# A change to a kernel

A Trainium2 kernel in raw Bass. Each change is traced through the code before it is run; then its result is given, and at the end why.

## The inputs

From the reference program:

~~~python
D_MODEL = 1024
BATCH = 1
SEQ = 128
DEPTH = 1
DEC_BATCH = 1
DEC_SEQ = 1024
PAST_LEN = 128
GRID_W = 64
EPS = 1e-6
NEG_INF = -1e30
N_BRANCH = 3
MIX_W = D_MODEL // 2
M_HEADS = 4
M_DH = MIX_W // M_HEADS
M_CHUNK = 128
C_GROUPS = 4
C_DG = MIX_W // C_GROUPS
C_CHUNK = 128
A_HEADS = 8
A_KV = 2
A_GROUP = A_HEADS // A_KV
A_DH = MIX_W // A_HEADS
A_KVW = A_KV * A_DH
WINDOW = 128
A_BLOCK = 128
ROPE_BASE = 10000.0
ROPE_AXIS = A_DH // 2
ROPE_FREQS = ROPE_AXIS // 2
N_KEYS = 128
N_EXPERTS = N_KEYS * N_KEYS
PEER_HEADS = 8
PEER_DK = 256
PEER_TOPK = 16
PEER_BLOCK = 128
IN_W = 7 * MIX_W + 4 * M_HEADS + 2 * A_KVW
kernel_name = 'hybrid_mlstm_gmlp_swa_peer_diffusion_step'
~~~

The reference program's inputs, by name, type and shape:

~~~text
x_prompt: float32 [1, 128, 1024]
x_sample: float32 [1, 1024, 1024]
cache_k: float32 [1, 1, 128, 2, 64]
cache_v: float32 [1, 1, 128, 2, 64]
state_C: float32 [1, 1, 2, 4, 128, 128]
state_n: float32 [1, 1, 2, 4, 128]
state_m: float32 [1, 1, 2, 4]
c: float32 [1, 1024]
c_ctx: float32 [1024]
w_ada: float32 [1, 1024, 6144]
b_ada: float32 [1, 6144]
g_norm1: float32 [1, 1024]
g_norm2: float32 [1, 1024]
w_in: float32 [1, 1024, 3856]
b_gates_m: float32 [1, 4, 4]
g_mlstm: float32 [1, 4, 128]
w_spatial: float32 [1, 4, 128, 128]
b_spatial: float32 [1, 4, 128]
sink: float32 [1, 8]
w_branch: float32 [1, 3, 512, 1024]
w_merge: float32 [1, 1024, 3072]
b_merge: float32 [1, 3072]
w_out: float32 [1, 1024, 1024]
w_peer_q: float32 [1, 1024, 2048]
peer_keys: float32 [1, 8, 2, 128, 128]
peer_u: float32 [1, 16384, 1024]
peer_v: float32 [1, 16384, 1024]
g_final: float32 [1024]
~~~

## The kernel

This version passes the check below. Parts that the changes do not touch are left out, as marked.

~~~python
from contextlib import ExitStack
import numpy as np
import concourse.bass as bass
from concourse import mybir
F32 = mybir.dt.float32
U32 = mybir.dt.uint32
ALU = mybir.AluOpType
ACT = mybir.ActivationFunctionType
AX_X = mybir.AxisListType.X
P = 128
D = 1024
DC = D // P
LAT = 8
TILES = 1 + LAT
EPS = 1e-6
MIX = D // 2
MH, MD = 4, 128
AH, AKV, AD = 8, 2, 64
IN_W = 7 * MIX + 4 * MH + 2 * AKV * AD
# ... lines 20 to 25 stand in the diff
class Steps:
    def __init__(self, eng, sem):
        self.eng, self.sem, self.base, self.n, self.i, self.per = eng, sem, 0, 0, None, 0
    def enter(self, i, per):
        self.base, self.n, self.i, self.per = self.base + self.n, 0, i, per
    def leave(self, turns):
        assert self.n == self.per, f"{self.sem}: {self.n} steps a turn, {self.per} said"
        self.base, self.n, self.i = self.base + self.per * turns, 0, None
# ... lines 34 to 36 left out
    def link(self, ins):
        ins.then_inc(self.sem, 1)
        self.n += 1
        self.eng.wait_ge(self.sem, self.value())
def is_first(t):
    return isinstance(t, int) and t == 0
def cols(ap, a, n):
    return ap[:, bass.ds(a, n)]
def row(ap, t):
    return ap[bass.ds(t, 1)].rearrange("a p n -> (a p) n")
def host_constants():
# ... lines 48 to 51 left out
    for axis in (pos // GRID_W, pos % GRID_W):
# ... lines 53 to 74 left out
    return {
# ... lines 76 to 78 left out
        "const_iota": np.tile(np.arange(TOPK, dtype=np.float32), (P, 1)),
# ... lines 80 to 83 left out
        sb = lambda n, s, d=F32: ctx.enter_context(nc.sbuf_tensor(n, s, d))
        sem = nc.alloc_semaphore
# ... lines 86 to 90 left out
        ps = [ctx.enter_context(nc.psum_tensor(f"mo_ps{u}", [P, 512], F32)) for u in range(2)]
        cond_in, bias_in, silu_done = sem("mo_cond_in"), sem("mo_bias_in"), sem("mo_silu_done")
        w_in_ = [sem(f"mo_w_in{u}") for u in range(2)]
        prod, mod_done, stored = sem("mo_prod"), sem("mo_mod_done"), sem("mo_stored")
        w_view = T["w_ada"][0].rearrange("(k p) n -> p k n", p=P)
        block = ctx.enter_context(nc.Block())
        @block.sync
        def _(sp):
            sp.dma_start(cond[:, 0, :], T["c_ctx"].rearrange("(k p) -> p k", p=P), allow_slow_non_contiguous=True).then_inc(cond_in, 16)
            sp.dma_start(cond[:, 1, :], T["c"][0].rearrange("(k p) -> p k", p=P), allow_slow_non_contiguous=True).then_inc(cond_in, 16)
            sp.dma_start(bias[:], T["b_ada"].to_broadcast([2, 6 * D])).then_inc(bias_in, 16)
            for u in range(2):
                sp.dma_start(wa[u][:], w_view[:, :, u * 512:u * 512 + 512]).then_inc(w_in_[u], 16)
            with sp.Fori(1, NB // 2) as i:
                for u in range(2):
                    sp.wait_ge(prod, 2 * i + u - 1)
                    sp.dma_start(wa[u][:], w_view[:, :, bass.ds((2 * i + u) * 512, 512)]).then_inc(w_in_[u], 16)
            sp.wait_ge(mod_done, NB)
            sp.dma_start(T["mod"], mod[:]).then_inc(stored, 16)
            sp.wait_ge(stored, 16)
        @block.scalar
        def _(act_eng):
            act_eng.wait_ge(cond_in, 32)
            nc.scalar.activation(act[:].rearrange("p k c -> p c k"), cond[:], ACT.Silu).then_inc(silu_done, 1)
        @block.tensor
        def _(pe):
            pe.wait_ge(silu_done, 1)
            def column_block(i, u, first):
                pe.wait_ge(w_in_[u], 16 * i + 16)
                if not first:
                    pe.wait_ge(mod_done, 2 * i + u - 1)
                for k in range(DC):
                    mm = nc.tensor.matmul(ps[u][0:2, :], act[:, k, :], wa[u][:, k, :], start=(k == 0), stop=(k == DC - 1))
                mm.then_inc(prod, 1)
            column_block(0, 0, True)
            column_block(0, 1, True)
            with pe.Fori(1, NB // 2) as i:
                for u in range(2):
                    column_block(i, u, False)
        @block.vector
        def _(dve):
            dve.wait_ge(bias_in, 16)
            with dve.Fori(0, NB // 2) as i:
                for u in range(2):
                    dve.wait_ge(prod, 2 * i + u + 1)
                    at = (2 * i + u) * 512
                    nc.vector.tensor_tensor(cols(mod, at, 512), ps[u][0:2, :], cols(bias, at, 512),
                                            ALU.add).then_inc(mod_done, 1)
# ... lines 139 to 143 left out
def project(nc, T, keep):
    with nc.cleanup_on_exit(), ExitStack() as ctx:
        sb = lambda n, s, d=F32: ctx.enter_context(nc.sbuf_tensor(n, s, d))
        sem = nc.alloc_semaphore
        bank = lambda n: ctx.enter_context(nc.psum_tensor(n, [P, 512], F32))
        ident, gates, kat, va = keep.ident, keep.gates, keep.kat, keep.va
# ... lines 150 to 172 left out
        ss = sb("pj_ss", [P, 8])
# ... lines 174 to 180 left out
        rows_in, small_in, rope_in, x_in = sem("pj_rows_in"), sem("pj_small_in"), sem("pj_rope_in"), sem("pj_x_in")
        rows2_in, half_set = sem("pj_rows2_in"), sem("pj_half_set")
        ws_t, ws_done = sem("pj_ws_t"), sem("pj_ws_done")
        ss_done, ms_done, rstd_done = sem("pj_ss_done"), sem("pj_ms_done"), sem("pj_rstd_done")
# ... lines 185 to 190 left out
        step = sem("pj_dve_step")
        block = ctx.enter_context(nc.Block())
        ZB = [(A0, 512, "d"), (A0 + 512, 256, "d"), (S0, 512, "a"), (U0, 512, "a"), (Q0, 512, "d"),
# ... lines 194 to 196 left out
        per = {"d": sum(b[2] == "d" for b in ZB), "a": sum(b[2] == "a" for b in ZB)}
# ... lines 198 to 282 left out
                def group(g, n, src, ready, value, rows=P):
                    pe.wait_ge(ready, value)
                    if not is_first(t) or g >= 2:
                        pe.wait_ge(t_out, t * NT + g - 1)
                    for a in range(n):
                        dst = ps_t[g % 2][0:rows, a * P:(a + 1) * P]
                        if rows < P:
                            tr = nc.tensor.matmul(dst, src(a), ident[:], start=True, stop=True)
                        else:
                            tr = nc.tensor.transpose(dst, src(a), ident[:])
                    tr.then_inc(t_done, 1)
# ... lines 294 to 416 left out
def mlstm(nc, T, keep):
    W = MD + 1
# ... lines 419 to 421 left out
    with nc.cleanup_on_exit(), ExitStack() as ctx:
        sb = lambda n, s, d=F32: ctx.enter_context(nc.sbuf_tensor(n, s, d))
        sem = nc.alloc_semaphore
        ident, gates, hd = keep.ident, keep.gates, keep.hd
# ... lines 426 to 452 left out
        ic = sb("ml_ic", [P, MH, W])
        tot = sb("ml_tot", [P, MH, W])
        den = sb("ml_den", [P, MH])
        cs = sb("ml_cs", [P, 2 * MH, P])
        ps = [ctx.enter_context(nc.psum_tensor(f"ml_ps{i}", [P, 512], F32)) for i in range(2)]
        ps_i, ps_l, ps_u = (ctx.enter_context(nc.psum_tensor(f"ml_ps_{n}", [P, 2, 512], F32)) for n in "ilu")
        banks = [ps_i[:, 0, :], ps_i[:, 1, :], ps_l[:, 0, :], ps_l[:, 1, :], ps_u[:, 0, :], ps_u[:, 1, :]]
        small_in, m0_in = sem("ml_small_in"), sem("ml_m0_in")
# ... lines 461 to 463 left out
        rows_t, rows_out, ones_set, zero_set = sem("ml_rows_t"), sem("ml_rows_out"), sem("ml_ones"), sem("ml_zero")
# ... lines 465 to 469 left out
        step = sem("ml_dve_step")
        block = ctx.enter_context(nc.Block())
        def order(eng, cell, between=None):
            for d in range(2):
                cell(d, 0, d, 0)
            if between is not None:
                between()
            with eng.Fori(0, LAT) as i:
                tiles = (i + 1, LAT - i)
                eng.to_reg(tiles[1])
                for d in range(2):
                    cell(2 * i + (2 + d), i + 1, d, tiles[d])
# ... lines 482 to 511 left out
        def _(pool):
            nc.gpsimd.memset(prev[:], 0.0).then_inc(zero_set, 1)
            for d in range(2):
                nc.gpsimd.memset(cn[d][:], 0.0).then_inc(zero_set, 1)
            for d in range(2):
                nc.gpsimd.memset(v1[d][:, :, MD:W], 1.0).then_inc(ones_set, 1)
# ... lines 518 to 747 left out
        sb = lambda n, s, d=F32: ctx.enter_context(nc.sbuf_tensor(n, s, d))
        sem = nc.alloc_semaphore
        bank = lambda n: ctx.enter_context(nc.psum_tensor(n, [P, 512], F32))
        ident, kat, va, hd = keep.ident, keep.kat, keep.va, keep.hd
# ... lines 752 to 771 left out
        ms = sb("at_ms", [P, MH])
# ... lines 773 to 779 left out
        small_in, ckt_t, ckt_out, half_set = (sem(f"at_{n}") for n in ("small_in", "ckt_t", "ckt_out", "half_set"))
        tile_in = [sem(f"at_tile_in{u}") for u in range(2)]
        s_done, top_done, pr_done, pt_t, pt_done, o_done = (sem(f"at_{n}") for n in ("s", "top", "pr", "pt_t", "pt", "o"))
        diff_done, es_done, ya_done, ym_done = (sem(f"at_{n}") for n in ("diff", "es", "ya", "ym"))
        ms_done, rstd_done, y_t, y_out, stored = (sem(f"at_{n}") for n in ("ms", "rstd", "y_t", "y_out", "stored"))
        step = sem("at_dve_step")
        block = ctx.enter_context(nc.Block())
        SCALE = AD ** -0.5
        def order(eng, tile):
            tile(0, 1, 0)
            with eng.Fori(0, LAT // 2) as i:
                for u in range(2):
                    tile(2 * i + (1 + u), u, i + u)
# ... lines 793 to 798 left out
            def load(t, u, n):
                if not isinstance(t, int) or t >= 2:
                    sp.wait_ge(ya_done, t - 1)
                    sp.wait_ge(ym_done, t - 1)
                sp.dma_start(qat[u][:], row(T["qat"], t)).then_inc(tile_in[u], 16)
                sp.dma_start(og[u][:], row(T["og"], t)).then_inc(tile_in[u], 16)
                if is_first(t):
                    sp.dma_start(win[u][:, 0:P], row(T["const_window"], 3)[:, 2 * P:3 * P]).then_inc(tile_in[u], 16)
                else:
                    sp.dma_start(win[u][:], row(T["const_window"], t - 1)).then_inc(tile_in[u], 16)
# ... lines 809 to 823 left out
        def _(pool):
            nc.gpsimd.memset(half[:], -0.5).then_inc(half_set, 1)
            pool.wait_ge(half_set, 1)
            def tile(t, u, n):
                pool.wait_ge(ms_done, t + 1)
                nc.gpsimd.tensor_tensor(rstd[:], ms[:], half[:], ALU.pow).then_inc(rstd_done, 1)
            order(pool, tile)
# ... lines 831 to 960 left out
def pairs(eng, tile):
    tile(0, 1, 0)
    with eng.Fori(0, LAT // 2) as i:
        for u in range(2):
            tile(2 * i + (1 + u), u, i + u)
def merge(nc, T, keep):
    NBR = 3
    NJ = 2 * NBR
    with nc.cleanup_on_exit(), ExitStack() as ctx:
        sb = lambda n, s, d=F32: ctx.enter_context(nc.sbuf_tensor(n, s, d))
        sem = nc.alloc_semaphore
        bank = lambda n: ctx.enter_context(nc.psum_tensor(n, [P, 512], F32))
        ident = keep.ident
# ... lines 974 to 987 left out
        tile_in = [sem(f"mg_tile_in{u}") for u in range(2)]
        g_done, p_done, sum_done, gate_done, prod_done = (sem(f"mg_{n}") for n in ("g", "p", "sum", "gate", "prod"))
        m_t, m_out, stored = (sem(f"mg_{n}") for n in ("m_t", "m_out", "stored"))
        step = sem("mg_dve_step")
        block = ctx.enter_context(nc.Block())
        @block.sync
        def _(sp):
            def load(t, u, n):
                if not isinstance(t, int) or t >= 2:
                    sp.wait_ge(p_done, NJ * (t - 1))
                sp.dma_start(ht[u][:].rearrange("p k n -> p (k n)"), row(T["ht"], t)).then_inc(tile_in[u], 16)
                flat = yt[u][:].rearrange("p b k n -> p b (k n)")
                sp.dma_start(flat[:, 0, :], row(T["yt"], t)[:, 0:MIX]).then_inc(tile_in[u], 16)
                sp.dma_start(flat[:, 1, :], row(T["yct"], t)).then_inc(tile_in[u], 16)
                sp.dma_start(flat[:, 2, :], row(T["yt"], t)[:, MIX:]).then_inc(tile_in[u], 16)
# ... lines 1003 to 1022 left out
        def _(pe):
# ... lines 1024 to 1031 left out
            def tile(t, u, n):
                pe.wait_ge(tile_in[u], 64 * n + 64)
                for j in range(NJ):
# ... lines 1035 to 1046 left out
                    for k in range(4):
                        mm = nc.tensor.matmul(ps_p[j % 2][:], yt[u][:, br, k, :], wb[:, br, k, half * 512:(half + 1) * 512], start=(k == 0), stop=(k == 3))
# ... lines 1049 to 1054 left out
        def _(act):
# ... lines 1056 to 1061 left out
            def tile(t, u, n):
                for j in range(NJ):
                    act.wait_ge(sum_done, NJ * t + j + 1)
                    if not is_first(t) or j >= 2:
                        act.wait_ge(prod_done, NJ * t + j - 1)
                    nc.scalar.activation(gate[j % 2][:], gsum[j % 2][:], ACT.Sigmoid).then_inc(gate_done, 1)
                    if j == 0 and not is_first(t):
                        out(t - 1)
# ... lines 1070 to 1072 left out
        def _(dve):
# ... lines 1074 to 1097 left out
            tile(0, 1, 0)
            with dve.Fori(0, LAT // 2) as i:
                s_.enter(i, 2 * (NJ - 2))
                for u in range(2):
# ... lines 1102 to 1108 stand in the diff
        bank = lambda n: ctx.enter_context(nc.psum_tensor(n, [P, 512], F32))
        ident = keep.ident
        wo = sb("rt_wo", [P, DC, D])
        wq = sb("rt_wq", [P, DC, HP * P])
        keyt = sb("rt_keyt", [P, HP, P])
        gate1, scale2, shift2, gain2 = (sb(f"rt_{n}", [P, D]) for n in ("gate1", "scale2", "shift2", "gain2"))
# ... lines 1115 to 1117 left out
        h2 = sb("rt_h2", [P, D])
        sq = sb("rt_sq", [P, D])
        h2t = sb("rt_h2t", [P, DC, P])
        qt = sb("rt_qt", [P, HP, P])
# ... lines 1122 to 1154 stand in the diff
            sp.dma_start(wo[:], T["w_out"][0].rearrange("(k p) n -> p k n", p=P)).then_inc(wo_in, 16)
            for dst, c in ((gate1, 2), (scale2, 4), (shift2, 3)):
# ... lines 1157 to 1182 stand in the diff
            nc.gpsimd.memset(half[:], -0.5).then_inc(half_set, 1)
            pool.dma_start(mt[:].rearrange("p k n -> p (k n)"), row(T["mt"], 0)).then_inc(mt_in, 16)
            pool.dma_start(x[:], T["x_prompt"][0]).then_inc(x_in, 16)
            pool.wait_ge(half_set, 1)
            def rsqrt(t):
                pool.wait_ge(ms_done, t + 1)
                nc.gpsimd.tensor_tensor(ss[:, 2:3], ss[:, 1:2], half[:], ALU.pow).then_inc(rstd_done, 1)
# ... lines 1190 to 1199 left out
        def _(pe):
# ... lines 1201 to 1208 left out
            def project_out(t):
# ... lines 1210 to 1212 left out
                for b in range(2):
                    if not is_first(t):
                        pe.wait_ge(x1_done, 2 * t + b - 1)
                    for k in range(DC):
                        mm = nc.tensor.matmul(ps_y[b][:], mt[:, k, :], wo[:, k, b * 512:(b + 1) * 512], start=(k == 0), stop=(k == DC - 1))
                    mm.then_inc(y_done, 1)
            def queries(t):
# ... lines 1220 to 1227 left out
                def query(b):
                    if not is_first(t) or b >= 2:
                        pe.wait_ge(qt_done, 4 * t + b - 1)
                    for a in range(4):
                        for k in range(DC):
                            mm = nc.tensor.matmul(ps_q[b % 2][:, a * P:(a + 1) * P], wq[:, k, (4 * b + a) * P:(4 * b + a + 1) * P],
                                                  h2t[:, k, :], start=(k == 0), stop=(k == DC - 1))
                    mm.then_inc(q_done, 1)
                def score(b):
# ... lines 1237 to 1239 left out
                    for a in range(4):
                        mm = nc.tensor.matmul(ps_s[b % 2][:, a * P:(a + 1) * P], qt[:, 4 * b + a, :], keyt[:, 4 * b + a, :], start=True, stop=True)
# ... lines 1242 to 1257 left out
        def _(act):
# ... lines 1259 to 1261 left out
            def square(t):
                act.wait_ge(x1_done, 2 * t + 2)
                nc.scalar.activation(sq[:], x1[:], ACT.Square, accum_out=ss[:, 0:1]).then_inc(ss_done, 1)
            def outs(t):
                for b in range(2):
# ... lines 1267 to 1269 left out
                    nc.scalar.copy(h2t[:, 4 * b:4 * b + 4, :].rearrange("p a n -> p (a n)"), ps_x[b][:]).then_inc(h2t_done, 1)
                def query(b):
                    act.wait_ge(q_done, 4 * t + b + 1)
                    if is_first(t):
                        act.wait_ge(key_t, 4)
                    else:
                        act.wait_ge(s_done, 4 * (t - 1) + b + 1)
                    nc.scalar.copy(qt[:, 4 * b:4 * b + 4, :].rearrange("p a n -> p (a n)"), ps_q[b % 2][:]).then_inc(qt_done, 1)
# ... lines 1278 to 1292 stand in the diff
            with act.Fori(0, LAT - 1) as i:
                square(i + 2)
                outs(i + 1)
            outs(LAT)
# ... lines 1297 to 1304 stand in the diff
                    dve.wait_ge(ss_done, t)
                dve.wait_ge(x_in, 16 * t + 16)
                for b in range(2):
                    half_ = slice(b * 512, (b + 1) * 512)
                    dve.wait_ge(y_done, 2 * t + b + 1)
                    s_.link(nc.vector.tensor_tensor(x1[:, half_], ps_y[b][:], gate1[:, half_], ALU.mult))
                    nc.vector.tensor_tensor(x1[:, half_], x1[:, half_], x[:, half_], ALU.add).then_inc(x1_done, 1)
                dve.wait_ge(ss_done, t + 1)
                nc.vector.tensor_scalar(ss[:, 1:2], ss[:, 0:1], 1.0 / D, EPS, ALU.mult, ALU.add).then_inc(ms_done, 1)
                dve.wait_ge(rstd_done, t + 1)
                if not is_first(t):
                    dve.wait_ge(h2_t, 2 * t)
# ... lines 1317 to 1403 stand in the diff
        acc = [sb(f"ex_acc{a}", [P, D]) for a in range(2)]
# ... lines 1405 to 1484 stand in the diff
                    for k in range(R):
                        dve.wait_ge(u_in[k], 16 * q + 16)
                        nc.vector.scalar_tensor_tensor(out=ring_u[:, k, :], in0=ring_u[:, k, :], scalar=1.0, in1=h2[u][:], op0=ALU.mult, op1=ALU.mult,
                                                       accum_out=cols(dots, g * R + k, 1)).then_inc(used_u, 1)
                dve.wait_ge(used_u, (t + 1) * PICKS + R)
                if not is_first(t):
# ... lines 1491 to 1508 stand in the diff
                nc.vector.tensor_scalar(ss[:, 1:2], ss[:, 0:1], 1.0 / D, EPS, ALU.mult, ALU.add).then_inc(ms_done, 1)
                dve.wait_ge(root_done, t + 1)
                s_.link(nc.vector.reciprocal(ss[:, 3:4], ss[:, 2:3]))
                s_.link(nc.vector.scalar_tensor_tensor(out=ss[:, 4:5], in0=ss[:, 3:4], scalar=ss[:, 1:2], in1=ss[:, 3:4], op0=ALU.mult, op1=ALU.mult))
                s_.link(nc.vector.tensor_scalar(ss[:, 4:5], ss[:, 4:5], -0.5, 1.5, ALU.mult, ALU.add))
                s_.link(nc.vector.tensor_tensor(ss[:, 4:5], ss[:, 4:5], ss[:, 3:4], ALU.mult))
# ... lines 1515 to 1536 stand in the diff
    with ExitStack() as ctx:
        keep.ident = ctx.enter_context(nc.sbuf_tensor("ident", [P, P], F32))
        with ExitStack() as mixer:
            keep.gates = mixer.enter_context(nc.sbuf_tensor("gates", [P, TILES, 16], F32))
            keep.kat = mixer.enter_context(nc.sbuf_tensor("kat", [AD, AKV, (TILES + 1) * P], F32))
            keep.va = mixer.enter_context(nc.sbuf_tensor("va", [P, TILES + 1, P], F32))
            project(nc, T, keep)
            keep.hd = mixer.enter_context(nc.sbuf_tensor("hd", [P, 2, TILES * MIX], F32))
# ... lines 1545 to 1554 left out
def kernel(**inputs):
# ... lines 1556 to 1558 left out
    arrays, ins, outs = {}, {}, {}
    given = {name: np.ascontiguousarray(inputs[name]) for name in _INS}
    for name, a in {**given, **host_constants()}.items():
        arrays[f"in_{name}"] = a
        ins[name] = nc.dram_tensor(f"in_{name}", a.shape, mybir.dt.from_np(a.dtype), kind="ExternalInput").ap()
    for name, shape in _OUTS:
        outs[name] = nc.dram_tensor(f"out_{name}", shape, F32, kind="ExternalOutput").ap()
# ... lines 1566 to 1568 left out
~~~

## The check

Each version is built for the chip and then run in the instruction-level simulator with its race detector on. The run must end, and the outputs must be finite and agree with the reference within bounds. A version can fail by a data race, a semaphore race, a deadlock, NaN or inf, wrong values, a read of memory that it has not written, or a refusal by the build. The simulator fills memory that was never written with NaN and refuses most reads of bytes that still belong to an earlier tile. The race detector takes semaphore waits and drains, with what follows from them, as order. Queue order serves between TensorE's matmuls and transposes, except in the row-tile case below; on another engine it does not order a compute instruction's write after an earlier compute instruction's read, whatever the distance. It also counts as data races, when nothing orders them, two engines on one PSUM bank and 32-partition quadrant, reads included; two matmuls from different row tiles of one tiling mode into one bank and quadrant; and two Pool instructions in which different Q7 cores both read or both write the same 16 partitions, the cores being counted from each operand's start partition. A wait on an engine's compute instruction covers its earlier compute instructions. Most reads of SBUF or PSUM bytes last written under another tensor's name are refused, padding included.

## Change 1, to the kernel above

~~~diff
--- before.py
+++ after.py
@@ -20,6 +20,7 @@
 NEXP = 16384
 PH, TOPK = 8, 16
 PICKS = PH * TOPK
+HP = 2 * PH
 GRID_W = 64
 NEG = -1e30
 BIG = -3.0e38
@@ -1102,7 +1103,6 @@
                     tile(2 * i + (1 + u), u, i + u)
             s_.leave(LAT // 2)
 def route(nc, T, keep):
-    HP = 2 * PH
     with nc.cleanup_on_exit(), ExitStack() as ctx:
         sb = lambda n, s, d=F32: ctx.enter_context(nc.sbuf_tensor(n, s, d))
         sem = nc.alloc_semaphore
@@ -1122,33 +1122,16 @@
         sc = sb("rt_sc", [P, HP, P])
         ss = sb("rt_ss", [P, 3])
         half = sb("rt_half", [P, 1])
-        hold = sb("rt_hold", [P, 1])
-        v16 = sb("rt_v16", [P, PH, 2, TOPK])
-        i16 = sb("rt_i16", [P, PH, 2, TOPK], U32)
-        i16f = sb("rt_i16f", [P, PH, 2, TOPK])
-        cand = sb("rt_cand", [P, PH, TOPK, TOPK])
-        vs = sb("rt_vs", [P, PH, TOPK])
-        ic = sb("rt_ic", [P, PH, TOPK], U32)
-        part = sb("rt_part", [P, PH, TOPK], U32)
-        partf = sb("rt_partf", [P, PH, TOPK])
-        oh = sb("rt_oh", [P, PH, TOPK, TOPK])
-        e12 = [sb(f"rt_e{a}", [P, PH, TOPK]) for a in range(2)]
-        ids = sb("rt_ids", [P, PH, TOPK], U32)
-        ex = sb("rt_ex", [P, PH, TOPK])
-        tot = sb("rt_tot", [P, PH])
-        gw = sb("rt_gw", [P, PH, TOPK])
-        iota = sb("rt_iota", [P, TOPK])
         ps_y = [bank(f"rt_ps_y{b}") for b in range(2)]
         ps_x = [bank(f"rt_ps_x{b}") for b in range(2)]
         ps_q = [bank(f"rt_ps_q{b}") for b in range(2)]
         ps_s = [bank(f"rt_ps_s{b}") for b in range(2)]
         wo_in, wq_in = sem("rt_wo_in"), sem("rt_wq_in")
-        keys_in, rows_in, rows2_in, small_in = (sem(f"rt_{n}") for n in ("keys_in", "rows_in", "rows2_in", "small_in"))
+        keys_in, rows_in, rows2_in = (sem(f"rt_{n}") for n in ("keys_in", "rows_in", "rows2_in"))
         mt_in, x_in, half_set, key_t, key_out = (sem(f"rt_{n}") for n in ("mt_in", "x_in", "half_set", "key_t", "key_out"))
         y_done, x1_done, ss_done, ms_done, rstd_done, h2_done = (sem(f"rt_{n}") for n in ("y", "x1", "ss", "ms", "rstd", "h2"))
         h2_t, h2t_done, q_done, qt_done, s_done, sc_done = (sem(f"rt_{n}") for n in ("h2_t", "h2t", "q", "qt", "sco", "sc"))
-        picked, ex_in, ex_done, ids_done, gw_done = (sem(f"rt_{n}") for n in ("picked", "ex_in", "ex", "ids", "gw"))
-        st_x1, st_h2, st_ids, st_gw, step = (sem(f"rt_{n}") for n in ("st_x1", "st_h2", "st_ids", "st_gw", "step"))
+        st_x1, st_h2, st_sc, step = (sem(f"rt_{n}") for n in ("st_x1", "st_h2", "st_sc", "step"))
         block = ctx.enter_context(nc.Block())
         @block.sync
         def _(sp):
@@ -1157,26 +1140,23 @@
                 sp.dma_start(dst[:], T["mod"][0:1, c * D:(c + 1) * D].to_broadcast([P, D])).then_inc(rows_in, 16)
             sp.dma_start(gain2[:], T["g_norm2"].to_broadcast([P, D])).then_inc(rows_in, 16)
             sp.dma_start(qt[:], T["peer_keys"][0].rearrange("h a k d -> k (h a) d")).then_inc(keys_in, 16)
-            sp.dma_start(iota[:], T["const_iota"]).then_inc(small_in, 16)
             sp.dma_start(wq[:], T["w_peer_q"][0].rearrange("(k p) n -> p k n", p=P)).then_inc(wq_in, 16)
             def store_norm(t):
                 sp.wait_ge(x1_done, 2 * t + 2)
                 sp.dma_start(row(T["x1"], t), x1[:]).then_inc(st_x1, 16)
                 sp.wait_ge(h2_done, t + 1)
                 sp.dma_start(row(T["h2"], t), h2[:]).then_inc(st_h2, 16)
-            def store_picks(t):
-                sp.wait_ge(ids_done, t + 1)
-                sp.dma_start(row(T["ids"], t), ids[:].rearrange("p h k -> p (h k)")).then_inc(st_ids, 16)
-                sp.wait_ge(gw_done, t + 1)
-                sp.dma_start(row(T["gw"], t), gw[:].rearrange("p h k -> p (h k)")).then_inc(st_gw, 16)
+            def store_scores(t):
+                sp.wait_ge(sc_done, 4 * t + 4)
+                sp.dma_start(row(T["sc"], t), sc[:].rearrange("p a n -> p (a n)")).then_inc(st_sc, 16)
             store_norm(0)
             for dst, c in ((gate1, 2), (scale2, 4), (shift2, 3)):
                 sp.dma_start(dst[:], T["mod"][1:2, c * D:(c + 1) * D].to_broadcast([P, D])).then_inc(rows2_in, 16)
             with sp.Fori(0, LAT) as i:
                 store_norm(i + 1)
-                store_picks(i)
-            store_picks(LAT)
-            for s in (st_x1, st_h2, st_ids, st_gw):
+                store_scores(i)
+            store_scores(LAT)
+            for s in (st_x1, st_h2, st_sc):
                 sp.wait_ge(s, 16 * TILES)
         @block.gpsimd
         def _(pool):
@@ -1278,15 +1258,13 @@
                 def score(b):
                     act.wait_ge(s_done, 4 * t + b + 1)
                     if not is_first(t):
-                        act.wait_ge(picked, t)
+                        act.wait_ge(st_sc, 16 * t)
                     nc.scalar.copy(sc[:, 4 * b:4 * b + 4, :].rearrange("p a n -> p (a n)"), ps_s[b % 2][:]).then_inc(sc_done, 1)
                 query(0)
                 for b in range(1, 4):
                     query(b)
                     score(b - 1)
                 score(3)
-                act.wait_ge(ex_in, t + 1)
-                nc.scalar.activation(ex[:], ex[:], ACT.Exp).then_inc(ex_done, 1)
             square(0)
             square(1)
             outs(0)
@@ -1297,8 +1275,6 @@
         @block.vector
         def _(dve):
             s_ = Steps(dve, step)
-            def carry():
-                nc.vector.memset(hold[:], 0.0)
             def norm(t):
                 if not is_first(t):
                     dve.wait_ge(st_x1, 16 * t)
@@ -1317,87 +1293,52 @@
                     dve.wait_ge(st_h2, 16 * t)
                 s_.link(nc.vector.scalar_tensor_tensor(out=h2[:], in0=x1[:], scalar=ss[:, 2:3], in1=scale2[:], op0=ALU.mult, op1=ALU.mult))
                 nc.vector.tensor_tensor(h2[:], h2[:], shift2[:], ALU.add).then_inc(h2_done, 1)
-            def top16(rows, values, indices):
-                n = len(rows)
-                for r in range(n):
-                    last = nc.vector.max(values[r][:, 0:8], rows[r])
-                s_.link(last)
-                carry()
-                for r in range(n):
-                    nc.vector.max_index(indices[r][:, 0:8], values[r][:, 0:8], rows[r])
-                for r in range(n):
-                    last = nc.vector.match_replace(rows[r], values[r][:, 0:8], rows[r], BIG)
-                s_.link(last)
-                carry()
-                for r in range(n):
-                    last = nc.vector.max(values[r][:, 8:16], rows[r])
-                s_.link(last)
-                carry()
-                for r in range(n):
-                    last = nc.vector.max_index(indices[r][:, 8:16], values[r][:, 8:16], rows[r])
-                s_.link(last)
-            FULL = [P, PH, TOPK, TOPK]
-            def picks(t):
-                dve.wait_ge(sc_done, 4 * t + 4)
-                carry()
-                hp = [(h, a) for h in range(PH) for a in range(2)]
-                top16([sc[:, r, :] for r in range(HP)], [v16[:, h, a, :] for h, a in hp], [i16[:, h, a, :] for h, a in hp])
-                nc.vector.tensor_copy(i16f[:], i16[:]).then_inc(picked, 1)
-                s_.link(nc.vector.tensor_tensor(cand[:], v16[:, :, 0, :].unsqueeze(3).to_broadcast(FULL),
-                                                v16[:, :, 1, :].unsqueeze(2).to_broadcast(FULL), ALU.add))
-                carry()
-                top16([cand[:, h].rearrange("p a b -> p (a b)") for h in range(PH)], [vs[:, h, :] for h in range(PH)],
-                      [ic[:, h, :] for h in range(PH)])
-                if not is_first(t):
-                    dve.wait_ge(ex_done, t)
-                nc.vector.tensor_tensor(ex[:], vs[:], vs[:, :, 0:1].to_broadcast([P, PH, TOPK]), ALU.subtract).then_inc(ex_in, 1)
-                for a in range(2):
-                    op, by = ((ALU.logical_shift_right, 4), (ALU.bitwise_and, TOPK - 1))[a]
-                    s_.link(nc.vector.tensor_scalar(part[:], ic[:], by, None, op))
-                    s_.link(nc.vector.tensor_copy(partf[:], part[:]))
-                    s_.link(nc.vector.tensor_tensor(oh[:], partf[:].unsqueeze(3).to_broadcast(FULL),
-                                                    iota[:].unsqueeze(1).unsqueeze(1).to_broadcast(FULL), ALU.is_equal))
-                    s_.link(nc.vector.tensor_tensor(oh[:], oh[:], i16f[:, :, a, :].unsqueeze(2).to_broadcast(FULL), ALU.mult))
-                    s_.link(nc.vector.tensor_reduce(e12[a][:], oh[:], AX_X, ALU.add))
-                if not is_first(t):
-                    dve.wait_ge(st_ids, 16 * t)
-                    dve.wait_ge(st_gw, 16 * t)
-                nc.vector.scalar_tensor_tensor(out=ids[:], in0=e12[0][:], scalar=float(P), in1=e12[1][:], op0=ALU.mult, op1=ALU.add).then_inc(ids_done, 1)
-                dve.wait_ge(ex_done, t + 1)
-                s_.link(nc.vector.tensor_reduce(tot[:], ex[:], AX_X, ALU.add))
-                s_.link(nc.vector.reciprocal(tot[:], tot[:]))
-                nc.vector.tensor_tensor(gw[:], ex[:], tot[:].unsqueeze(2).to_broadcast([P, PH, TOPK]), ALU.mult).then_inc(gw_done, 1)
             def scale_rows():
                 s_.link(nc.vector.scalar_tensor_tensor(out=scale2[:], in0=scale2[:], scalar=1.0, in1=gain2[:], op0=ALU.add, op1=ALU.mult))
             dve.wait_ge(rows_in, 64)
-            dve.wait_ge(small_in, 16)
             scale_rows()
             norm(0)
             dve.wait_ge(rows2_in, 48)
             scale_rows()
-            norm(1)
-            picks(0)
-            with dve.Fori(0, LAT - 1) as i:
-                s_.enter(i, 3 + 4 + 1 + 4 + 10 + 2)
-                norm(i + 2)
-                picks(i + 1)
-            s_.leave(LAT - 1)
-            picks(LAT)
+            with dve.Fori(0, LAT) as i:
+                s_.enter(i, 3)
+                norm(i + 1)
+            s_.leave(LAT)
 def experts(nc, T, keep):
-    R = 16
-    NG = PICKS // R
+    R = TOPK
+    NG = PH
+    ND = 10
+    NPE = R - ND
     with nc.cleanup_on_exit(), ExitStack() as ctx:
         sb = lambda n, s, d=F32: ctx.enter_context(nc.sbuf_tensor(n, s, d))
         sem = nc.alloc_semaphore
+        ident = keep.ident
         ring_u = sb("ex_ring_u", [P, R, D])
         ring_v = sb("ex_ring_v", [P, R, D])
-        ids = [sb(f"ex_ids{u}", [P, PICKS], U32) for u in range(2)]
-        gw = [sb(f"ex_gw{u}", [P, PICKS]) for u in range(2)]
+        sc = sb("ex_sc", [P, HP * P])
         h2 = [sb(f"ex_h2{u}", [P, D]) for u in range(2)]
         x1 = [sb(f"ex_x1{u}", [P, D]) for u in range(2)]
+        ids = [sb(f"ex_ids{u}", [P, PICKS], U32) for u in range(2)]
+        ex = [sb(f"ex_ex{u}", [P, PH, TOPK]) for u in range(2)]
         idx_u, idx_v = ([sb(f"ex_idx_{n}{b}", [P, R], U32) for b in range(2)] for n in "uv")
         hold = sb("ex_hold", [P, 1])
+        iota = sb("ex_iota", [P, TOPK])
+        zero = sb("ex_zero", [P, P])
+        diag = sb("ex_diag", [P, NPE, P])
         gate2, gfin = sb("ex_gate2", [P, D]), sb("ex_gfin", [P, D])
+        head = sb("ex_head", [P, 2, P])
+        v16 = sb("ex_v16", [P, 2, TOPK])
+        i16 = sb("ex_i16", [P, 2, TOPK], U32)
+        i16f = sb("ex_i16f", [P, 2, TOPK])
+        cand = sb("ex_cand", [P, TOPK, TOPK])
+        vs = sb("ex_vs", [P, TOPK])
+        ic = sb("ex_ic", [P, TOPK], U32)
+        part = sb("ex_part", [P, 2, TOPK], U32)
+        partf = sb("ex_partf", [P, 2, TOPK])
+        oh = sb("ex_oh", [P, 2, TOPK, TOPK])
+        e12 = sb("ex_e12", [P, 2, TOPK])
+        tot = sb("ex_tot", [P, PH])
+        gw = sb("ex_gw", [P, PH, TOPK])
         dots = sb("ex_dots", [P, PICKS])
         gelu = sb("ex_gelu", [P, PICKS])
         wts = sb("ex_wts", [P, PICKS])
@@ -1405,80 +1346,196 @@
         x2 = sb("ex_x2", [P, D])
         y = sb("ex_y", [P, D])
         ss = sb("ex_ss", [P, 5])
+        ps = ctx.enter_context(nc.psum_tensor("ex_ps", [P, 2, 512], F32))
         rows_in, rows2_in = sem("ex_rows_in"), sem("ex_rows2_in")
         tile_in = [sem(f"ex_tile_in{u}") for u in range(2)]
+        sc_in, picked, sc_used = sem("ex_sc_in"), sem("ex_picked"), sem("ex_sc_used")
         u_in, v_in = [sem(f"ex_u_in{k}") for k in range(R)], [sem(f"ex_v_in{k}") for k in range(R)]
-        used_u, used_v, copied_u, copied_v, waited = (sem(f"ex_{n}") for n in ("used_u", "used_v", "copied_u", "copied_v", "waited"))
-        dots_done, gelu_done, x2_done, ss_done, ms_done, root_done, y_done, stored, step = (
-            sem(f"ex_{n}") for n in ("dots", "gelu", "x2", "ss", "ms", "root", "y", "stored", "step"))
+        used_u, used_vd, used_vp, copied_u, copied_v, waited = (
+            sem(f"ex_{n}") for n in ("used_u", "used_vd", "used_vp", "copied_u", "copied_v", "waited"))
+        ex_in, ex_done, dots_done, gelu_done, wts_done, diag_done, pv_done, x2_done, ss_done, ms_done, root_done, y_done, stored, step = (
+            sem(f"ex_{n}") for n in ("ex_in", "ex", "dots", "gelu", "wts", "diag", "pv", "x2", "ss", "ms", "root", "y", "stored", "step"))
+        zero_set, step2 = sem("ex_zero_set"), sem("ex_step2")
         block = ctx.enter_context(nc.Block())
+        def order(eng, tile):
+            tile(0, 1, 0)
+            with eng.Fori(0, LAT // 2 - 1) as i:
+                for u in range(2):
+                    tile(2 * i + (1 + u), u, i + u)
+            for u in range(2):
+                tile(LAT - 1 + u, u, LAT // 2 - 1 + u)
         @block.sync
         def _(sp):
-            def load(t, u, n):
+            def load(t, u):
                 if not isinstance(t, int) or t >= 2:
                     sp.wait_ge(y_done, t - 1)
-                sp.dma_start(ids[u][:], row(T["ids"], t)).then_inc(tile_in[u], 16)
-                sp.dma_start(gw[u][:], row(T["gw"], t)).then_inc(tile_in[u], 16)
                 sp.dma_start(h2[u][:], row(T["h2"], t)).then_inc(tile_in[u], 16)
                 sp.dma_start(x1[u][:], row(T["x1"], t)).then_inc(tile_in[u], 16)
+            def load_scores(t):
+                if not is_first(t):
+                    sp.wait_ge(sc_used, NG * t)
+                sp.dma_start(sc[:], row(T["sc"], t)).then_inc(sc_in, 16)
             y_lat = T["y_sample"][0].rearrange("(t p) d -> t p d", p=P)
             def store(t):
                 sp.wait_ge(y_done, t + 1)
                 sp.dma_start(row(y_lat, t - 1), y[:]).then_inc(stored, 16)
-            load(0, 1, 0)
+            load_scores(0)
+            sp.dma_start(iota[:], T["const_iota"]).then_inc(rows_in, 16)
+            load(0, 1)
+            load_scores(1)
             sp.dma_start(gate2[:], T["mod"][0:1, 5 * D:6 * D].to_broadcast([P, D])).then_inc(rows_in, 16)
             sp.dma_start(gfin[:], T["g_final"].rearrange("(a d) -> a d", a=1).to_broadcast([P, D])).then_inc(rows_in, 16)
-            load(1, 0, 0)
+            load(1, 0)
             sp.wait_ge(y_done, 1)
             sp.dma_start(T["y_prompt"][0], y[:]).then_inc(stored, 16)
             sp.dma_start(gate2[:], T["mod"][1:2, 5 * D:6 * D].to_broadcast([P, D])).then_inc(rows2_in, 16)
-            load(2, 1, 1)
+            load_scores(2)
+            load(2, 1)
             store(1)
             with sp.Fori(0, LAT // 2 - 1) as i:
                 for u in range(2):
-                    load(2 * i + (3 + u), u, i + 1 + u)
+                    load_scores(2 * i + (3 + u))
+                    load(2 * i + (3 + u), u)
                     store(2 * i + (2 + u))
             store(LAT)
             sp.wait_ge(stored, 16 * TILES)
         @block.gpsimd
         def _(pool):
+            nc.gpsimd.memset(zero[:], 0.0).then_inc(zero_set, 1)
             def tile(t, u, n):
-                pool.wait_ge(tile_in[u], 64 * n + 64)
-                pool.sem_inc(waited, 1)
-                for table, ring, idx, used, arrived, copied in (
-                        (T["peer_u"], ring_u, idx_u, used_u, u_in, copied_u), (T["peer_v"], ring_v, idx_v, used_v, v_in, copied_v)):
-                    with pool.Fori(0, NG // 2) as g2:
+                def group(g2, b, table, ring, idx, arrived, copied, waits):
+                    q = t * NG + g2 * 2 + b
+                    for used, first, per in waits:
+                        pool.wait_ge(used, q * per + 1)
+                    nc.gpsimd.tensor_copy(idx[b][:], cols(ids[u], g2 * (2 * R) + b * R, R)).then_inc(copied, 1)
+                    pool.wait_ge(copied, q + 1)
+                    pool.sem_inc(waited, 1)
+                    for k in range(R):
+                        used, first, per = [w for w in waits if k >= w[1]][-1]
+                        if k > first:
+                            pool.wait_ge(used, q * per + (k - first + 1))
+                            pool.sem_inc(waited, 1)
+                        nc.gpsimd.indirect_dma_start(ring[:, k, :], None, table[0], bass.IndirectOffsetOnAxis(
+                            ap=idx[b][:, k:k + 1], axis=0)).then_inc(arrived[k], 16)
+                with pool.Fori(0, NG // 2) as g2:
+                    for b in range(2):
+                        pool.wait_ge(picked, t * NG + g2 * 2 + (b + 1))
+                        group(g2, b, T["peer_u"], ring_u, idx_u, u_in, copied_u, ((used_u, 0, R),))
+                with pool.Fori(0, NG // 2) as g2:
+                    for b in range(2):
+                        group(g2, b, T["peer_v"], ring_v, idx_v, v_in, copied_v, ((used_vd, 0, ND), (used_vp, ND, NPE)))
+            order(pool, tile)
+        @block.tensor
+        def _(pe):
+            pe.wait_ge(zero_set, 1)
+            pe.wait_ge(rows_in, 48)
+            def tile(t, u, n):
+                if not is_first(t):
+                    pe.wait_ge(x2_done, t)
+                for b in range(2):
+                    nc.tensor.matmul(ps[:, b, :], zero[:], gfin[:, b * 512:(b + 1) * 512], start=True, stop=False)
+                with pe.Fori(0, NG) as g:
+                    q = t * NG + g
+                    for j in range(NPE):
+                        pe.wait_ge(diag_done, q * NPE + (j + 1))
+                        pe.wait_ge(v_in[ND + j], 16 * q + 16)
                         for b in range(2):
-                            q = t * NG + g2 * 2 + b
-                            pool.wait_ge(used, q * R + 1)
-                            nc.gpsimd.tensor_copy(idx[b][:], cols(ids[u], g2 * (2 * R) + b * R, R)).then_inc(copied, 1)
-                            pool.wait_ge(copied, q + 1)
-                            pool.sem_inc(waited, 1)
-                            for k in range(R):
-                                if k:
-                                    pool.wait_ge(used, q * R + k + 1)
-                                    pool.sem_inc(waited, 1)
-                                nc.gpsimd.indirect_dma_start(ring[:, k, :], None, table[0], bass.IndirectOffsetOnAxis(
-                                    ap=idx[b][:, k:k + 1], axis=0)).then_inc(arrived[k], 16)
-            pairs(pool, tile)
+                            mm = nc.tensor.matmul(ps[:, b, :], diag[:, j, :], ring_v[:, ND + j, b * 512:(b + 1) * 512], start=False, stop=False)
+                        mm.then_inc(used_vp, 1)
+                for b in range(2):
+                    mm = nc.tensor.matmul(ps[:, b, :], zero[:], gfin[:, b * 512:(b + 1) * 512], start=False, stop=True)
+                mm.then_inc(pv_done, 1)
+            order(pe, tile)
         @block.scalar
         def _(act):
+            act.wait_ge(ex_in, 1)
+            nc.scalar.activation(ex[1][:], ex[1][:], ACT.Exp).then_inc(ex_done, 1)
             def tile(t, u, n):
                 act.wait_ge(dots_done, t + 1)
                 nc.scalar.activation(gelu[:], dots[:], ACT.Gelu_apprx_tanh).then_inc(gelu_done, 1)
+                act.wait_ge(wts_done, t + 1)
+                nc.scalar.copy(ss[:, 3:4], ss[:, 2:3])
+                with act.Fori(0, NG) as g:
+                    q = t * NG + g
+                    for j in range(NPE):
+                        act.wait_ge(used_vp, q * NPE + (j + 1))
+                        nc.scalar.activation(diag[:, j, :], ident[:], ACT.Copy, scale=cols(wts, g * R + (ND + j), 1)).then_inc(diag_done, 1)
+                if not (isinstance(t, int) and t == LAT):
+                    act.wait_ge(ex_in, t + 2)
+                    nc.scalar.activation(ex[1 - u][:], ex[1 - u][:], ACT.Exp).then_inc(ex_done, 1)
                 act.wait_ge(x2_done, t + 1)
                 nc.scalar.activation(acc[1][:], x2[:], ACT.Square, accum_out=ss[:, 0:1]).then_inc(ss_done, 1)
                 act.wait_ge(ms_done, t + 1)
                 nc.scalar.activation(ss[:, 2:3], ss[:, 1:2], ACT.Sqrt).then_inc(root_done, 1)
-            pairs(act, tile)
+            order(act, tile)
         @block.vector
         def _(dve):
-            s_ = Steps(dve, step)
-            nc.vector.memset(ss[:, 0:1], 0.0).then_inc(used_u, R)
-            nc.vector.memset(ss[:, 1:2], 0.0).then_inc(used_v, R)
-            dve.wait_ge(rows_in, 32)
+            nc.vector.memset(hold[:], 0.0).then_inc(used_u, R)
+            nc.vector.memset(ss[:], 1.0).then_inc(used_vd, ND)
+            nc.vector.memset(gw[:, 0, 0:1], 0.0).then_inc(used_vp, NPE)
+            dve.wait_ge(rows_in, 48)
+            def pick(link, t, u, g):
+                dve.wait_ge(sc_in, 16 * t + 16)
+                link(nc.vector.tensor_copy(head[:].rearrange("p a n -> p (a n)"), cols(sc, g * (2 * P), 2 * P)), sc_used)
+                def top16(rows, values, indices):
+                    for r, v in zip(rows, values):
+                        last = nc.vector.max(v[:, 0:8], r)
+                    link(last)
+                    nc.vector.memset(hold[:], 0.0)
+                    for r, v, i in zip(rows, values, indices):
+                        last = nc.vector.max_index(i[:, 0:8], v[:, 0:8], r)
+                    link(last)
+                    nc.vector.memset(hold[:], 0.0)
+                    for r, v in zip(rows, values):
+                        last = nc.vector.match_replace(r, v[:, 0:8], r, BIG)
+                    link(last)
+                    nc.vector.memset(hold[:], 0.0)
+                    for r, v in zip(rows, values):
+                        last = nc.vector.max(v[:, 8:16], r)
+                    link(last)
+                    nc.vector.memset(hold[:], 0.0)
+                    for r, v, i in zip(rows, values, indices):
+                        last = nc.vector.max_index(i[:, 8:16], v[:, 8:16], r)
+                    link(last)
+                nc.vector.memset(hold[:], 0.0)
+                top16([head[:, a, :] for a in range(2)], [v16[:, a, :] for a in range(2)], [i16[:, a, :] for a in range(2)])
+                nc.vector.tensor_copy(i16f[:], i16[:])
+                square = [P, TOPK, TOPK]
+                link(nc.vector.tensor_tensor(cand[:], v16[:, 0, :].unsqueeze(2).to_broadcast(square),
+                                             v16[:, 1, :].unsqueeze(1).to_broadcast(square), ALU.add))
+                nc.vector.memset(hold[:], 0.0)
+                top16([cand[:].rearrange("p a b -> p (a b)")], [vs[:]], [ic[:]])
+                nc.vector.tensor_tensor(cols(ex[u][:].rearrange("p h k -> p (h k)"), g * TOPK, TOPK), vs[:],
+                                        vs[:, 0:1].to_broadcast([P, TOPK]), ALU.subtract)
+                nc.vector.tensor_scalar(part[:, 0, :], ic[:], 4, None, ALU.logical_shift_right)
+                link(nc.vector.tensor_scalar(part[:, 1, :], ic[:], TOPK - 1, None, ALU.bitwise_and))
+                link(nc.vector.tensor_copy(partf[:], part[:]))
+                both = [P, 2, TOPK, TOPK]
+                link(nc.vector.tensor_tensor(oh[:], partf[:].unsqueeze(3).to_broadcast(both),
+                                             iota[:].unsqueeze(1).unsqueeze(1).to_broadcast(both), ALU.is_equal))
+                link(nc.vector.tensor_tensor(oh[:], oh[:], i16f[:].unsqueeze(2).to_broadcast(both), ALU.mult))
+                link(nc.vector.tensor_reduce(e12[:], oh[:], AX_X, ALU.add))
+                link(nc.vector.scalar_tensor_tensor(out=cols(ids[u], g * TOPK, TOPK), in0=e12[:, 0, :], scalar=float(P), in1=e12[:, 1, :],
+                                                    op0=ALU.mult, op1=ALU.add), picked)
+            NL = 5 + 1 + 5 + 1 + 1 + 3
+            step_of = lambda t, g, c: (t * NG + g) * NL + c
+            def pick_at(t, u, g):
+                count = [0]
+                def link(ins, named=None):
+                    if named is not None:
+                        ins.then_inc(named, 1)
+                        dve.wait_ge(named, t * NG + g + 1)
+                        return
+                    ins.then_inc(step, 1)
+                    count[0] += 1
+                    dve.wait_ge(step, step_of(t, g, count[0]))
+                pick(link, t, u, g)
+                assert count[0] == NL, count
+                nc.vector.memset(hold[:], 0.0)
+            s_ = Steps(dve, step2)
             def tile(t, u, n):
-                dve.wait_ge(tile_in[u], 64 * n + 64)
+                last_tile = isinstance(t, int) and t == LAT
+                dve.wait_ge(tile_in[u], 32 * n + 32)
                 nc.vector.memset(hold[:], 0.0)
                 with dve.Fori(0, NG) as g:
                     q = t * NG + g
@@ -1491,18 +1548,31 @@
                     dve.wait_ge(ss_done, t)
                 nc.vector.memset(acc[0][:], 0.0).then_inc(dots_done, 1)
                 s_.link(nc.vector.memset(acc[1][:], 0.0))
+                dve.wait_ge(ex_done, t + 1)
+                s_.link(nc.vector.tensor_reduce(tot[:], ex[u][:], AX_X, ALU.add))
+                s_.link(nc.vector.reciprocal(tot[:], tot[:]))
+                s_.link(nc.vector.tensor_tensor(gw[:], ex[u][:], tot[:].unsqueeze(2).to_broadcast([P, PH, TOPK]), ALU.mult))
                 dve.wait_ge(gelu_done, t + 1)
-                s_.link(nc.vector.tensor_tensor(wts[:], gelu[:], gw[u][:], ALU.mult))
+                if not is_first(t):
+                    dve.wait_ge(diag_done, t * NG * NPE)
+                nc.vector.tensor_tensor(wts[:], gelu[:], gw[:].rearrange("p h k -> p (h k)"), ALU.mult).then_inc(wts_done, 1)
+                dve.wait_ge(wts_done, t + 1)
                 nc.vector.memset(hold[:], 0.0)
                 with dve.Fori(0, NG) as g:
                     q = t * NG + g
-                    for k in range(R):
+                    for k in range(ND):
                         dve.wait_ge(v_in[k], 16 * q + 16)
-                        dve.wait_ge(used_v, q * R + k + (R - 1))
+                        dve.wait_ge(used_vd, q * ND + (k + ND - 1))
                         nc.vector.scalar_tensor_tensor(out=acc[k % 2][:], in0=ring_v[:, k, :], scalar=cols(wts, g * R + k, 1),
-                                                       in1=acc[k % 2][:], op0=ALU.mult, op1=ALU.add).then_inc(used_v, 1)
-                dve.wait_ge(used_v, (t + 1) * PICKS + R)
+                                                       in1=acc[k % 2][:], op0=ALU.mult, op1=ALU.add).then_inc(used_vd, 1)
+                    if not last_tile:
+                        pick_at(t + 1, 1 - u, g)
+                dve.wait_ge(used_vd, (t + 1) * NG * ND + ND)
+                if not last_tile:
+                    nc.vector.memset(hold[:], 0.0).then_inc(ex_in, 1)
                 s_.link(nc.vector.tensor_tensor(acc[0][:], acc[0][:], acc[1][:], ALU.add))
+                dve.wait_ge(pv_done, t + 1)
+                s_.link(nc.vector.tensor_tensor(acc[0][:], acc[0][:], ps[:].rearrange("p b n -> p (b n)"), ALU.add))
                 s_.link(nc.vector.tensor_tensor(acc[0][:], acc[0][:], gate2[:], ALU.mult))
                 nc.vector.tensor_tensor(x2[:], acc[0][:], x1[u][:], ALU.add).then_inc(x2_done, 1)
                 dve.wait_ge(ss_done, t + 1)
@@ -1515,22 +1585,28 @@
                 if not is_first(t):
                     dve.wait_ge(stored, 16 * t)
                 nc.vector.scalar_tensor_tensor(out=y[:], in0=x2[:], scalar=ss[:, 4:5], in1=gfin[:], op0=ALU.mult, op1=ALU.mult).then_inc(y_done, 1)
+            with dve.Fori(0, NG) as g:
+                pick_at(0, 1, g)
+            nc.vector.memset(hold[:], 0.0).then_inc(ex_in, 1)
             tile(0, 1, 0)
             dve.wait_ge(rows2_in, 16)
-            with dve.Fori(0, LAT // 2) as i:
-                s_.enter(i, 2 * 8)
+            PER = 11
+            with dve.Fori(0, LAT // 2 - 1) as i:
+                s_.enter(i, 2 * PER)
                 for u in range(2):
                     tile(2 * i + (1 + u), u, i + u)
-            s_.leave(LAT // 2)
+            s_.leave(LAT // 2 - 1)
+            for u in range(2):
+                tile(LAT - 1 + u, u, LAT // 2 - 1 + u)
 SCRATCH = {"mod": [2, 6 * D], "ht": [TILES, P, D], "kv": [TILES, P, 2 * MIX], "og": [TILES, P, MIX],
            "qat": [TILES, AD, AH * P], "qkt": [TILES, P, 2 * MIX], "yct": [TILES, P, MIX],
            "yt": [TILES, P, 2 * MIX], "mt": [TILES, P, D], "x1": [TILES, P, D], "h2": [TILES, P, D],
-           "gw": [TILES, P, PICKS], "ids": [TILES, P, PICKS]}
+           "sc": [TILES, P, HP * P]}
 class Keep:
     pass
 def trunk(nc, ins, outs, phases=99, debug=False):
     kind = {"kind": "ExternalOutput"} if debug else {}
-    scratch = {name: nc.dram_tensor(f"s_{name}", shape, U32 if name == "ids" else F32, **kind).ap() for name, shape in SCRATCH.items()}
+    scratch = {name: nc.dram_tensor(f"s_{name}", shape, F32, **kind).ap() for name, shape in SCRATCH.items()}
     T = {**ins, **outs, **scratch}
     modulate(nc, T)
     keep = Keep()
~~~

### Trace

**1. The diff, hunk by hunk.**
- Constants: `HP = 2 * PH` (16) becomes global.
- `route` buffers: picking tiles and `small_in`, `picked`, `ex_in`, `ex_done`, `ids_done`, `gw_done` go; `st_sc` arrives.
- `route` SP: `store_scores` writes `sc` to DRAM.
- `route` ACT: `score` waits on `st_sc`; the Exp goes.
- `route` DVE: `top16` and `picks` go; the loop runs `norm(i + 1)` over LAT trips, `s_.enter(i, 3)`.
- `experts` buffers: `sc`, `ex`, `iota`, `zero`, `diag`, `head`, the pick tiles, `gw`, PSUM `ps` of two banks.
- `experts` semaphores: `sc_in`, `picked`, `sc_used`, `used_vd`, `used_vp`, `ex_in`, `ex_done`, `wts_done`, `diag_done`, `pv_done`, `zero_set`, `step2`.
- `experts` SP: `load_scores`, and a new order of loads.
- `experts` Pool: `group` with split waits. PE: new block. ACT: `diag` and Exp. DVE: `pick_at`, reduced V loop, `ps` add.
- Scratch: `sc` replaces `gw` and `ids`.

**2. `route` step count.** `norm` links twice in the `b` loop and once for `h2`: 3. `s_.enter(i, 3)` agrees, and `s_.leave(LAT)` covers 8 turns. Only `norm` and the removed picks used these steps.

**3. `route` scores.** ACT writes `sc` of tile t after `act.wait_ge(st_sc, 16 * t)`. For t=1 that is 16, the store of tile 0. SP issues `store_norm(1)` and then `store_scores(0)`. Could `store_norm(1)` need ACT to get past tile 1's scores? `norm(1)` needs `ss_done` 2, and `square(1)` stands before `outs(0)`, so it does not. For a middle trip, i=4: `store_norm(5)` needs `square(5)`, which ACT runs before `outs(4)`; then `store_scores(4)`. The last, `store_scores(LAT)`, waits `sc_done` 36, which is 4*8+4. The PE ordering lines are left out; the printed waits show no cycle.

**4. `route` scale rows.** SP overwrites `scale2` after `store_norm(0)`, which waits `h2_done` 1; DVE rescales after `rows2_in` 48. This pair keeps its order.

**5. `experts` space.** The rings take 131072 bytes; with `sc` 8192, `h2` and `x1` 16384, `gate2` and `gfin` 8192, `acc`, `x2`, `y` 16384, `diag` 3072 and about 10 KB of small tiles the sum is near 194000 of about 212,800. That is well clear of the limit. `ps` occupies two PSUM banks.

**6. `experts` SP start, by hand.** The first lines are:
`load_scores(0)`: t=0 is first, no wait; `sc_in` will reach 16.
`sp.dma_start(iota[:], ...)`: `rows_in` will reach 16.
`load(0, 1)`: int below 2, no wait.
`load_scores(1)`: `is_first(1)` is false, so `sp.wait_ge(sc_used, NG * t)` asks for 8.
Only after that wait come `gate2` and `gfin`, with `rows_in` going to 32 and 48.

**7. Who raises `sc_used` to 8?** The single increment is in `pick`: `link(nc.vector.tensor_copy(head[:]..., cols(sc, ...)), sc_used)`. It runs once per group, and `pick_at(0, 1, g)` over NG=8 gives the 8.

**8. Can DVE reach `pick_at(0, 1, g)`?** The DVE block runs three memsets (giving `used_u` 16, `used_vd` 10, `used_vp` 6), then `dve.wait_ge(rows_in, 48)`. The definitions follow, and the first `pick_at` comes later. So DVE needs all three increments of `rows_in` before it copies any head of scores. SP has issued only the `iota` load, so `rows_in` stops at 16. SP waits for `sc_used` 8, DVE waits for `rows_in` 48, and each supplies what the other needs.

**9. Does anything else raise either semaphore?** The sync, gpsimd, tensor, scalar and vector blocks of `experts` are printed in this region. `rows_in` is raised by `iota`, `gate2` and `gfin` alone, all on SP, and the last two stand behind the wait. A DMA queued after a sequencer wait is not issued until the wait passes; the Trainium skill's DMA page states that semaphore waits happen on the issuing sequencer before dispatch. PE also waits `rows_in` 48, ACT waits `ex_in` 1 and Pool waits `picked` 1, both of which come from DVE after its picks. No engine escapes, and the cycle does not depend on timing.

**10. Remaining places, Pool.** For V, k=0 waits `used_vd` q*10+1 and `used_vp` q*6+1 at the top; k=11 waits `used_vp` q*6+2. With the seeds 10 and 6 these mean that slot k of group q-1 is consumed. Reuse of `idx_v[b]` two groups later is covered by both top waits.

**11. `diag` and `wts`.** ACT at q, j waits `used_vp` 6q+j+1: PE has finished slot j of group q-1. DVE rewrites `wts` after `diag_done` t*48, the whole of the preceding tiles. At t=1 that is 48, as it should be.

**12. PSUM accumulation.** The zero matmul with `start=True` clears and zeroes each bank, and later ones add, in line with the Trainium skill's PSUM page on `first_mm`. DVE reads `ps` after `pv_done` t+1, and PE restarts after `x2_done` t, so no bank is shared in time.

**13. Exp and steps.** `ex_in` reaches 1 after the initial picks and t+2 after tile t; ACT asks for those values. `NL` is 5+1+5+1+1+3 = 16, matching the unnamed links. Tile links: acc memset 1, `tot` and `gw` 3, sum, `ps`, gate 3, tail 4, giving 11 = `PER`.

**14. ACT's copy of `ss[:, 2:3]` into `ss[:, 3:4]`.** `memset(ss[:], 1.0)` wrote both; `wts_done` orders the copy after it, and `root_done` orders DVE's reciprocal after the copy.

**15. Weighing.** The later protocol balances, and no build refusal showed in the printed lines. The fault met first, on every schedule, is at the entry of `experts`: `load_scores(1)` blocks SP ahead of the `gate2` and `gfin` loads, while DVE's `rows_in` 48 stands ahead of the picks. The forecast is a deadlock.

Verdict before the run: it deadlocks (chance of passing: 3 in 100).

### Result

The version deadlocked.

~~~text
DeadlockException: Deadlock detected!
simulate(): machine quiescent with 17 timeline(s) still parked — deadlock:
  Core 0: DVE waits for SP, SP waits for DVE.
  The program has branches, so an instruction said to be still to come may never run.
  Core 0: DVE is stuck at I-8407 (RegisterMove, just after kernel.py:1475): ex_rows_in (Sem100) is 16 and must be >= 48. SP I-4950 (DMACopy, kernel.py:1386) would add 16, but comes 1 instruction after I-4949, where SP is stuck; 1 more instruction would add to it.
  Core 0: SP is stuck at I-4949 (DMACopy, kernel.py:1377): ex_sc_used (Sem106) is 0 and must be >= 8. DVE I-8412 (TensorCopy, kernel.py:1479) would add 1, but comes 4 instructions after I-8407, where DVE is stuck; 4 more instructions would add to it.
  Core 0: ACT is stuck at I-7967 (Activation, kernel.py:1452): ex_ex_in (Sem145) is 0 and
~~~

## Trying a fix

Steps 6 to 9 already found this fault: `ex_rows_in` is 16 of 48 at the DVE wait, and `ex_sc_used` is 0 of 8 at the SP wait of `load_scores(1)`. The `gate2` and `gfin` loads must be issued ahead of that wait. The message is cut within its ACT line.

~~~diff
--- before.py
+++ after.py
@@ -1383,7 +1383,7 @@
             sp.dma_start(iota[:], T["const_iota"]).then_inc(rows_in, 16)
             load(0, 1)
-            load_scores(1)
             sp.dma_start(gate2[:], T["mod"][0:1, 5 * D:6 * D].to_broadcast([P, D])).then_inc(rows_in, 16)
             sp.dma_start(gfin[:], T["g_final"].rearrange("(a d) -> a d", a=1).to_broadcast([P, D])).then_inc(rows_in, 16)
+            load_scores(1)
             load(1, 0)
             sp.wait_ge(y_done, 1)
~~~

All three `rows_in` loads now precede SP's first blocking wait, so DVE passes 48, copies eight heads and raises `sc_used` to 8. Tile 1's scores then arrive before the picks inside tile 0 ask for `sc_in` 32. No count or allocation changes. The later waits balance on paper: 16 pick steps, 11 tile steps and the `diag`, PE and V ring protocol. The risk left is a data race or value fault that the early stop hid. Chance of passing: 86 in 100.

The patched version failed with a data race.

~~~text
RaceCondition: Single-core race (core 0)
WRITE(ex_hold) without proper synchronization with prior op WRITE(ex_hold) which is DVE instruction #1468, but this WRITE is only synchronized with DVE instructions through #1467.
Prior Instruction I-8514 : DVE Memset wait:S[ex_picked]>=R[DVE_tmp_8419] out=[dt.float32@ex_hold_set:[[1, 128], [1, 1]]] mode=Const constant=0 
Current Instruction I-8517 : DVE Memset out=[dt.float32@ex_hold_set:[[1, 128], [1, 1]]] mode=Const constant=0  update:S[ex_ex_in]++1
~~~

### A second try, on top of the first

The first try's cause was right: SP and DVE get past the entry, and a race it hid now shows. I-8514 is the memset of `hold` that ends `pick_at`; it carries the wait on `picked`, and is DVE #1468. I-8517 writes `hold` again and raises `ex_in`, as the added line after the picking loop or its twin in `tile` does. The last wait before either reaches at most the link to `picked`, #1467; the wait on `used_vd` in `tile` counts older instructions. Queue order does not serve on DVE. After the first loop, the `hold` memset at the head of `tile(0, 1, 0)` has the same gap, as nothing on DVE waits for `ex_in`. A repair must give both signals bytes of their own; this one also adds one DVE wait for `ex_in` before tile 0.

~~~diff
--- before.py
+++ after.py
@@ -1323,4 +1323,5 @@
         idx_u, idx_v = ([sb(f"ex_idx_{n}{b}", [P, R], U32) for b in range(2)] for n in "uv")
         hold = sb("ex_hold", [P, 1])
+        told = sb("ex_told", [P, 1])
         iota = sb("ex_iota", [P, TOPK])
         zero = sb("ex_zero", [P, P])
@@ -1570,5 +1571,5 @@
                 dve.wait_ge(used_vd, (t + 1) * NG * ND + ND)
                 if not last_tile:
-                    nc.vector.memset(hold[:], 0.0).then_inc(ex_in, 1)
+                    nc.vector.memset(told[:], 0.0).then_inc(ex_in, 1)
                 s_.link(nc.vector.tensor_tensor(acc[0][:], acc[0][:], acc[1][:], ALU.add))
                 dve.wait_ge(pv_done, t + 1)
@@ -1588,5 +1589,6 @@
             with dve.Fori(0, NG) as g:
                 pick_at(0, 1, g)
-            nc.vector.memset(hold[:], 0.0).then_inc(ex_in, 1)
+            nc.vector.memset(told[:], 0.0).then_inc(ex_in, 1)
+            dve.wait_ge(ex_in, 1)
             tile(0, 1, 0)
             dve.wait_ge(rows2_in, 16)
~~~

The signals no longer touch `hold`. The new wait covers the last `pick_at` memset and the first `told` memset before tile 0 writes; in later tiles the accumulator sum's link covers both. The wait needs only DVE's own increment, so no cycle arises. `PER` and `NL` stay, and one small tile fits. The other `hold` writes have links between them. A later race or wrong value remains possible, since the run stopped during the first picks or a tile. Chance of passing: 80 in 100.

The patched version passed the check.

The pass confirms that SP and DVE leave the entry and that `hold` is ordered; the patched version was not run on a chip. It cures both faults and gives up no part of the change. No run tested the `told` tile and the `ex_in` wait apart. "A repair must give both signals bytes of their own" is false: with the `ex_in` wait kept, a wait or drain that covers the `pick_at` memset, placed ahead of each signal, would also serve. "during the first picks" is false: an `ex_in` memset follows a finished picking loop. The first try's "Tile 1's scores then arrive before the picks inside tile 0 ask" is not guaranteed: DVE's wait for `sc_in` 32 holds the picks until they arrive.

## Why change 1 failed

The first rule comes from the code: a wait must not stand ahead of the only increments that its own satisfaction depends on. Before the change, the `gate2` and `gfin` loads stood behind loads that had no wait at that point. Moving `load_scores(1)` below them cures that fault; it must stay ahead of `sp.wait_ge(y_done, 1)`, since tile 0 picks for tile 1.

The second rule comes from the check: two DVE writes of the same bytes need a wait or a drain that covers the first of them. A memset without an increment is covered only by a wait on a later compute instruction of its engine or by a drain. Before the change, a link or a counted wait stood between any two `hold` writes.

A chip would hang too on the first fault (not run): the Trainium skill's DMA page says semaphore waits happen on the issuing sequencer before dispatch, and its page on hangs lists unsatisfiable waits as a cause. The second fault could not change a result: every write to `hold` in `experts` stores 0.0 and nothing there reads it. For those writes the second patch only gives the order that the check asks for.

The trace in hindsight. Steps 6 to 9 decided the change's own result. Recounted: 3 links in `norm`, `NL` 16, `PER` 11, `sc_done` 36, and the slot waits of step 10 all hold. One clause of step 2 is false: besides `norm` and the removed picks, `scale_rows` also links on `step`, but outside the loop, so the 3 stands. Step 3 rested in part on left-out PE lines, as it says. The first run settled the entry cycle. "The later protocol balances" in step 15 was too broad: the trace never compared the `hold` writes at the end of `pick_at` with those that follow. The patched version passed, so the code of steps 10 to 14 met no fault in the check.

To carry over. When a change adds a load with a wait to a start-up sequence on one queue, list the loads behind it and check that the engine meant to satisfy the wait does not first need one of them. After a deadlock is cured, check the code that it hid as well: in this check even two DVE writes to a dummy tile need a covering wait or drain between them.
